# A change to a kernel

A Trainium2 kernel in raw Bass for eight cores. Each change is traced through the code before it is run; then its result is given, and at the end why.

## The inputs

From the reference program:

~~~python
D_MODEL = 2048
BATCH = 1
SEQ = 8192
DEPTH = 1
EPS = 1e-6
MEM_LEN = 256
CHUNK = 128
A_GROUP_DIM = 128
A_GROUPS = D_MODEL // A_GROUP_DIM
A_WIDTH = A_GROUPS * A_GROUP_DIM
QK_NOPE = 128
QK_ROPE = 64
V_DIM = 128
MLA_HEADS = D_MODEL // V_DIM
Q_LORA = 512
KV_LORA = 512
MLA_WIDTH = MLA_HEADS * V_DIM
QK_DIM = QK_NOPE + QK_ROPE
ROPE_THETA = 10000.0
Q_BLOCK = 128
MEM_HEADS = 4
MEM_HEAD_DIM = D_MODEL // MEM_HEADS
MEM_WIDTH = MEM_HEADS * MEM_HEAD_DIM
N_BRANCH = 3
BRANCH_WIDTH = D_MODEL
IN_SIZES = (A_WIDTH, A_WIDTH, A_WIDTH,
            Q_LORA, KV_LORA, QK_ROPE, MLA_WIDTH,
            MEM_WIDTH, MEM_WIDTH)
IN_TOTAL = int(sum(IN_SIZES))
IN_SPLITS = [int(o) for o in np.cumsum(IN_SIZES)[:-1]]
kernel_name = "hybrid_gmlp_mla_memory_gated"
def setup_inputs(seed: int = 0) -> dict:
    key = jax.random.key(seed)
    ks = jax.random.split(key, 24)
    f32 = jnp.float32
    L, D = DEPTH, D_MODEL
    def w(k, shape, fan_in):
        return jax.random.normal(k, shape, f32) * (fan_in ** -0.5)
    def gain(k, shape):
        return 1.0 + 0.02 * jax.random.normal(k, shape, f32)
    def bias(k, shape):
        return 0.01 * jax.random.normal(k, shape, f32)
    return {
        "x": jax.random.normal(ks[0], (BATCH, SEQ, D), f32),
        "mem": jax.random.normal(ks[1], (BATCH, MEM_LEN, D), f32),
        "positions": jnp.broadcast_to(jnp.arange(SEQ, dtype=jnp.int32)[None], (BATCH, SEQ)),
        "g_pre": gain(ks[2], (L, D)),
        "w_in": w(ks[3], (L, D, IN_TOTAL), D),
        "a_ln_g": gain(ks[4], (L, A_WIDTH)),
        "a_ln_b": bias(ks[5], (L, A_WIDTH)),
        "a_w_s": w(ks[6], (L, A_GROUPS, CHUNK, CHUNK), CHUNK),
        "a_b_s": gain(ks[7], (L, A_GROUPS, CHUNK)),
        "q_norm_g": gain(ks[8], (L, Q_LORA)),
        "w_uq": w(ks[9], (L, Q_LORA, MLA_HEADS * QK_DIM), Q_LORA),
        "kv_norm_g": gain(ks[10], (L, KV_LORA)),
        "w_ukv": w(ks[11], (L, KV_LORA, MLA_HEADS * (QK_NOPE + V_DIM)), KV_LORA),
        "mem_norm_g": gain(ks[12], (L, D)),
        "w_mem_kv": w(ks[13], (L, D, 2 * MEM_WIDTH), D),
        "w_gate": w(ks[14], (L, D, N_BRANCH * D), D),
        "b_gate": bias(ks[15], (L, N_BRANCH * D)),
        "w_branch": w(ks[16], (L, N_BRANCH, BRANCH_WIDTH, D), BRANCH_WIDTH),
        "w_out": w(ks[17], (L, D, D), D),
        "g_post": gain(ks[18], (L, D)),
    }
~~~

## The kernel

This version passes the check below. Parts that the changes do not touch are left out, as marked.

~~~python
import numpy as np
import concourse.bass as bass
import concourse.mybir as mybir
from concourse.bass_utils import run_bass_kernel_spmd
F32 = mybir.dt.float32
BF16 = mybir.dt.bfloat16
I32 = mybir.dt.int32
AF = mybir.ActivationFunctionType
ALU = mybir.AluOpType
AX = mybir.AxisListType
P = 128
S = 8192
# ... lines 13 to 21 left out
PC = {}
# ... lines 23 to 26 left out
    PC[_name] = _n
# ... lines 28 to 46 left out
def prep_inputs(inp):
# ... lines 48 to 53 left out
    wu, wv, wza, wcq, wckv, wkr, wzb, wqm, wzm = [w_in[:, o[i]:o[i + 1]] for i in range(9)]
# ... lines 55 to 57 left out
    wcQ = np.ascontiguousarray(wcq.reshape(16, P, 512).transpose(1, 0, 2))
# ... lines 59 to 118 left out
class _Op:
    __slots__ = ("eng", "fn", "reads", "writes", "dma", "key", "ndma", "deps", "needed", "token", "waits", "idx")
class Sched:
# ... lines 122 to 136 left out
    def add(self, eng, fn, reads=(), writes=()):
        op = _Op()
        op.eng, op.fn, op.reads, op.writes = eng, fn, self.pages(reads), self.pages(writes)
        op.dma, op.key, op.ndma = False, None, 0
        op.idx = len(self.ops)
        self.ops.append(op)
        return op
    def dma(self, eng, fn, key, n, reads=(), writes=()):
        op = self.add(eng, fn, reads, writes)
        op.dma, op.key, op.ndma = True, key, n
        return op
    def finalize(self):
# ... lines 149 to 166 left out
        for op in self.ops:
            keep = {}
            for i, kind in op.deps.items():
                src = self.ops[i]
# ... lines 171 to 203 left out
    def emit(self, nc, block, sems, final_waits):
        by_eng = {e: [op for op in self.ops if op.eng == e] for e in self.ENGS}
        def run(e, h):
            for op in by_eng[e]:
                for s, v in op.waits:
                    h.wait_ge(sems[s], v)
                if op.dma:
                    op.fn(h, sems["dma:" + op.key])
# ... lines 212 to 233 left out
def build():
# ... lines 235 to 242 left out
    wcQ_d = dt("wcQ", [P, 16, 512], F32, kind="ExternalInput").ap()
# ... lines 244 to 254 left out
    sb = lambda name, shape, dtype: es.enter_context(nc.sbuf_tensor(name, shape, dtype))
# ... lines 256 to 260 left out
    stat = sb("stat", [P, 256], F32)
    ps = es.enter_context(nc.psum_tensor("ps", [P, 8, 512], F32))
    sc = Sched()
# ... lines 264 to 271 left out
    def pair(b):
        return ps[:, b:b + 2, :].rearrange("p b c -> p (b c)")
    def pregs(b, n=2):
        return tuple("ps%d" % (b + i) for i in range(n))
    def mm32(out_pair_b, w3, act3, h, ks):
        ins = None
        for k in ks:
            for half in range(2):
                ins = h.matmul(ps[:, out_pair_b + half, :], w3[:, k, :], act3(k)[:, half * 512:(half + 1) * 512],
# ... lines 281 to 285 left out
    halfpi = stat[:, 255:256]
    def load_piece(idx, dst_ap, region, key):
        def fn(h, sem, idx=idx, dst_ap=dst_ap):
            h.dma_start(out=dst_ap, in_=wts[idx]).then_inc(sem, 16)
        sc.dma("pool", fn, key, 1, writes=(region,))
    class WStream:
# ... lines 292 to 310 left out
        def prefetch(self, n=None):
            self._issue_upto(self.used + (len(self.bufs) if n is None else n))
    cnt_ = {"eb": 0, "sb": 0, "pt": 0, "ob": 0, "mb": 0, "pp": 0, "sg": 0}
# ... lines 314 to 323 left out
    wcq = v3(98, 16, 512)
    for q in range(4):
        place(("wcA", q), 80 + 4.5 * q, 4.5)
    place("wcQ", 98, 16)
    xa = [v3(114 + 16 * i, 16, 512) for i in range(2)]
    sq = v3(146, 16, 512)
    for q in range(4):
        for i in range(2):
            place(("xa", i, q), 114 + 16 * i + 4 * q, 4)
        place(("sq", q), 146 + 4 * q, 4)
# ... lines 334 to 350 left out
    sc.dma("sp", lambda h, sem: h.dma_start(out=small[:], in_=small_d[:, :]).then_inc(sem, 16), "small", 1, writes=("small",))
    posi = stat[:, 128:192].bitcast(I32)
    sc.dma("sp", lambda h, sem: h.dma_start(out=posi, in_=pos_tm[:, :]).then_inc(sem, 16), "posi", 1, writes=("posi",))
    sc.add("dve", lambda h: h.memset(ones[:], 1.0), writes=("ones",))
    sc.add("dve", lambda h: h.memset(halfpi, float(np.pi / 2)), writes=("halfpi",))
    sc.add("dve", lambda h: h.memset(stat[:, 0:128], 1.0), writes=("st0", "st1"))
    def load_xa(u, parts):
        n, b = ORDER[u], u % 2
        per = 16 // parts
        for q in range(parts):
            def fn(h, sem, q=q):
                h.dma_start(out=v2(114 + 16 * b + 16 // parts * q, 512 * per), in_=xaT[n][:, q * per * 512:(q + 1) * per * 512]).then_inc(sem, 16)
            sc.dma("pool", fn, "xa%d_%d" % (b, q), 1, writes=(("xa", b, q),) if parts == 4 else tuple(("xa", b, r) for r in range(4)))
    ORDER = [1, 3, 0, 2, 5, 4, 7, 6, 9, 8, 11, 10, 13, 12, 15, 14]
    for q in range(4):
        def ld(h, sem, q=q):
            h.dma_start(out=wca[:, 4 * q:4 * q + 4, :], in_=wcA_d[:, 4 * q:4 * q + 4, :]).then_inc(sem, 16)
        sc.dma("pool", ld, "wcA%d" % q, 1, writes=(("wcA", q),))
        def ldx(h, sem, q=q):
            h.dma_start(out=v2(114 + 4 * q, 2048), in_=xaT[ORDER[0]][:, q * 2048:(q + 1) * 2048]).then_inc(sem, 16)
# ... lines 371 to 376 stand in the diff
                                                       scalar2=None, op0=ALU.mult), reads=(reg, "small"), writes=(reg,))
    n_t = 2048
    scr = [v2(16 * k + 8, n_t, F32) for k in range(4)]
    for k in range(4):
        place(("scr", k), 16 * k + 8, 8)
    def table_ops(ang, n, a, kf, m, ii, outs):
        ra, rk, rm, ri = [("scr", k) for k in range(4)]
        ops = []
        add = lambda *x, **y: ops.append(lambda: sc.add(*x, **y))
        ang(add, a, ra)
        add("dve", lambda h: h.tensor_scalar(out=ii, in0=a, scalar1=1.0 / TWO_PI, scalar2=None, op0=ALU.mult), reads=(ra,), writes=(ri,))
        add("dve", lambda h: h.tensor_copy(out=kf, in_=ii), reads=(ri,), writes=(rk,))
        add("dve", lambda h: h.scalar_tensor_tensor(out=a, in0=kf, scalar=-C1, in1=a, op0=ALU.mult, op1=ALU.add), reads=(rk, ra), writes=(ra,))
        add("dve", lambda h: h.scalar_tensor_tensor(out=a, in0=kf, scalar=-C2, in1=a, op0=ALU.mult, op1=ALU.add), reads=(rk, ra), writes=(ra,))
        add("dve", lambda h: h.tensor_scalar(out=m, in0=a, scalar1=float(np.pi), scalar2=-TWO_PI, op0=ALU.is_gt, op1=ALU.mult), reads=(ra,), writes=(rm,))
        add("dve", lambda h: h.tensor_tensor(out=a, in0=a, in1=m, op=ALU.add), reads=(ra, rm), writes=(ra,))
        add("dve", lambda h: h.tensor_scalar(out=m, in0=a, scalar1=float(-np.pi), scalar2=TWO_PI, op0=ALU.is_lt, op1=ALU.mult), reads=(ra,), writes=(rm,))
        add("dve", lambda h: h.tensor_tensor(out=a, in0=a, in1=m, op=ALU.add), reads=(ra, rm), writes=(ra,))
        add("dve", lambda h: h.scalar_tensor_tensor(out=kf, in0=a, scalar=-1.0, in1=a, op0=ALU.mult, op1=ALU.min), reads=(ra,), writes=(rk,))
# ... lines 396 to 403 left out
    posf = stat[:, 192:256 - 1]
    tabs = v2(64, 4096, F32).rearrange("p (n s c) -> p n s c", n=16, s=2)
    KPE = tuple(("kpe2", n) for n in range(16))
    v16 = lambda ap: ap.rearrange("p (n c) -> p n c", n=16)
    def ang_all(add, a, ra):
        for half in range(2):
            add("dve", lambda h, half=half: h.tensor_copy(out=stat[:, 192:224], in_=posi[:, half * 32:half * 32 + 32]), reads=("posi",), writes=("posf",))
            add("dve", lambda h, half=half: h.tensor_tensor(out=a[:, half * 1024:(half + 1) * 1024].rearrange("p (b f) -> p b f", f=32),
                                               in0=stat[:, 192:224].unsqueeze(2).broadcast_to([P, 32, 32]),
                                               in1=small[:, SM_IF:SM_IF + 32].unsqueeze(1).broadcast_to([P, 32, 32]), op=ALU.mult),
                reads=("posf", "small"), writes=(ra,))
    tops = table_ops(ang_all, n_t, scr[0], scr[1], scr[2], scr[3].bitcast(I32),
                     [("cos", tabs[:, :, 0, :], v16, slice(0, P), KPE), ("sin", tabs[:, :, 1, :], v16, slice(0, P), KPE)])
# ... lines 417 to 421 left out
    def ang_own(add, a, ra):
        add("sp_dma", None)
        add("dve", lambda h: h.tensor_scalar(out=a, in0=scr[3][:, 0:1024].bitcast(I32), scalar1=invf, scalar2=None, op0=ALU.mult), reads=(("scr", 3), "small"), writes=(ra,))
    half_t = [s[:, 0:1024] for s in scr]
    idv = lambda ap: ap
    qops = [lambda: sc.dma("sp", lambda h, sem: h.dma_start(out=half_t[3].bitcast(I32), in_=pos_own[0:1, :].to_broadcast([P, 1024])).then_inc(sem, 16),
                           "posq", 1, writes=(("scr", 3),))]
    qops += table_ops(ang_own, 1024, half_t[0], half_t[1], half_t[2], half_t[3].bitcast(I32),
                      [("cos", Tq[0:64, :], idv, slice(0, 64), ("Tq0",)), ("ss", Tq[64:128, :], idv, slice(64, 128), ("Tq1",))])[1:]
    XA = lambda b: tuple(("xa", b, q) for q in range(4))
    scale_cq = [True]
    NQ, NQ_ = 2, 2
    def tile_main(u):
        n, xb_ = ORDER[u], u % 2
        own = n % 2 == 0
        p_ = u % 2
        xt = xa[xb_]
        kr = 4 + p_
        st = 40 * p_
        ssq, mt, vals, fs = stat[:, st:st + 5], stat[:, st + 5:st + 10], stat[:, st + 10:st + 20], stat[:, st + 20:st + 30]
        sr = "st%d" % p_
        jk = ("ckvn", n)
        for b in range(4):
            sc.add("act", lambda h, b=b: h.activation(out=sq[:, 4 * b:4 * b + 4, :], in_=xt[:, 4 * b:4 * b + 4, :], func=AF.Square),
                   reads=(("xa", xb_, b),), writes=(("sq", b),))
            if u >= NQ:
                break
        def lat(b, bank, q, is_q):
            def mm(h):
                ins = None
                for k in range(4 * q, 4 * q + 4):
                    xs = xt[:, k, b * 128:(b + 1) * 128]
                    if is_q:
                        ins = h.matmul(ps[:, bank, :], xs, wcq[:, k, :], start=(k == 0), stop=(k == 15))
                    else:
                        h.matmul(ps[:, bank, :], xs, wca[:, k, 0:512], start=(k == 0), stop=(k == 15))
                        ins = h.matmul(ps[:, kr, b * 64:(b + 1) * 64], xs, wca[:, k, 512:576],
                                       start=(k == 0 and (u >= NQ or b == 0)), stop=(k == 15), skip_group_check=(u < NQ))
                return ins
            sc.add("pe", mm, reads=(("xa", xb_, q), "wcQ" if is_q else ("wcA", q)), writes=pregs(bank, 1) + (() if is_q else pregs(kr, 1)))
        def lat_out(slot, bank):
            sc.add("dve", lambda h: h.tensor_copy(out=craw[:, slot, :], in_=ps[:, bank, :]), reads=pregs(bank, 1), writes=(("craw", slot),))
            sc.add("act", lambda h: h.activation(out=ckvn[:, 0, n * 512:(n + 1) * 512], in_=craw[:, slot, :], func=AF.Square, accum_out=ssq[:, slot:slot + 1]),
                   reads=(("craw", slot),), writes=(jk, sr))
        if u < NQ:
            banks = [rot("mb", 4) for _ in range(4)]
            for q in range(4):
                for b in range(4):
                    lat(b, banks[b], q, 0)
                if u == 1 and q == 2:
                    tile_tail(0)
            for b in range(4):
                lat_out(b, banks[b])
            for op in tops[-2:] if u == 0 else ():
# ... lines 476 to 484 stand in the diff
                    for q in range(4):
                        lat(0 if is_q else b, bank, q, is_q)
                    lat_out(slot, bank)
                if b == 1:
                    tile_tail(u - 1)
        if own:
            j = n // 2
            def mm_bc(h):
                ins = None
                for k in range(16):
                    ins = h.matmul(ps[:, kr, 384:512], ones[:], sq[:, k, 0:128], start=(k == 0), stop=(k == 15))
                return ins
            sc.add("pe", mm_bc, reads=tuple(("sq", q) for q in range(4)) + ("ones",), writes=pregs(kr, 1))
        def mm_ms(h):
            ins = None
            for b in range(4):
                for k in range(16):
                    ins = h.matmul(ps[:, kr, 256 + b:257 + b], sq[:, k, b * 128:(b + 1) * 128], ones[:, 0:1], start=(k == 0), stop=(k == 15))
            return ins
        sc.add("pe", mm_ms, reads=tuple(("sq", q) for q in range(4)) + ("ones",), writes=pregs(kr, 1))
        sc.add("dve", lambda h: h.tensor_scalar(out=vals[:, 5:9], in0=ps[:, kr, 256:260], scalar1=1.0 / D, scalar2=EPS, op0=ALU.mult, op1=ALU.add),
               reads=pregs(kr, 1), writes=(sr,))
        sc.add("dve", lambda h: h.tensor_scalar(out=mt, in0=ssq, scalar1=1.0 / 512, scalar2=None, op0=ALU.mult), reads=(sr,), writes=(sr,))
        sc.add("dve", lambda h: h.scalar_tensor_tensor(out=vals[:, 0:4], in0=vals[:, 5:9], scalar=EPS, in1=mt[:, 0:4], op0=ALU.mult, op1=ALU.add), reads=(sr,), writes=(sr,))
        if own:
            sc.add("dve", lambda h: h.scalar_tensor_tensor(out=vals[:, 4:5], in0=vals[:, 5:6], scalar=EPS, in1=mt[:, 4:5], op0=ALU.mult, op1=ALU.add), reads=(sr,), writes=(sr,))
        sc.add("act", lambda h: h.activation(out=vals[:, 0:9], in_=vals[:, 0:9], func=AF.Sqrt), reads=(sr,), writes=(sr,))
        sc.add("dve", lambda h: h.reciprocal(out=fs[:, 0:9], in_=vals[:, 0:9]), reads=(sr,), writes=(sr,))
        for slot in range(5 if own else 4):
            sc.add("dve", lambda h, slot=slot: h.tensor_scalar(out=cn[:, slot, :], in0=craw[:, slot, :], scalar1=fs[:, slot:slot + 1], scalar2=None, op0=ALU.mult),
# ... lines 515 to 520 left out
        sc.add("dve", lambda h: h.tensor_tensor(out=krs.rearrange("p b d c -> p b (d c)"), in0=ps[:, kr, 0:256].rearrange("p (b c) -> p b c", b=4),
                                              in1=fs[:, 5:9].unsqueeze(2).broadcast_to([P, 4, 64]), op=ALU.mult), reads=pregs(kr, 1) + (sr,), writes=("krs",))
        sc.add("dve", lambda h: h.tensor_tensor(out=kra, in0=krs, in1=ct, op=ALU.mult), reads=("krs", kp), writes=("kra",))
        sc.add("dve", lambda h: h.tensor_tensor(out=krb, in0=krs, in1=sn, op=ALU.mult), reads=("krs", kp), writes=("krb",))
# ... lines 525 to 528 left out
    def tile_tail(u):
# ... lines 530 to 534 left out
        tsl = slice(n * 512, (n + 1) * 512)
        for i in range(2):
# ... lines 537 to 542 left out
            sc.add("pe", tr, reads=tuple(("cn", b) for b in range(4)) + ("ident",), writes=pregs(6 + i, 1))
# ... lines 544 to 549 left out
        for kk_ in range(2):
            sc.add("act", lambda h, kk_=kk_: h.activation(out=ckvn[:, kk_, tsl], in_=tb[0][:, kk_ * 512:(kk_ + 1) * 512], func=AF.Copy,
                                                         scale=small[:, SM_KVG + kk_:SM_KVG + kk_ + 1]), reads=pregs(6, 1) + ("small",), writes=(("ckvn", n),))
            sc.add("dve", lambda h, kk_=kk_: h.tensor_scalar(out=ckvn[:, 2 + kk_, tsl], in0=tb[1][:, kk_ * 512:(kk_ + 1) * 512],
                                                            scalar1=small[:, SM_KVG + 2 + kk_:SM_KVG + 3 + kk_], scalar2=None, op0=ALU.mult),
                   reads=pregs(7, 1) + ("small",), writes=(("ckvn", n),))
        sc.add("act", lambda h: h.activation(out=kpe2[:, tsl], in_=kt_[:, 0:512], func=AF.Copy), reads=pregs(kr, 1), writes=(("kpe2", n),))
        if own:
            j = n // 2
            bank = rot("mb", 4)
# ... lines 560 to 566 left out
            for k in range(4):
                sc.add("dve", lambda h, k=k: h.tensor_scalar(out=cqn[:, k, j * 128:(j + 1) * 128], in0=qb[:, k * 128:(k + 1) * 128],
                                                           scalar1=small[:, SM_QNG + k:SM_QNG + k + 1], scalar2=None, op0=ALU.mult),
# ... lines 570 to 575 left out
    VAUG = tuple(("vaug", t) for t in range(16))
# ... lines 577 to 582 left out
        for hf in range(2):
# ... lines 584 to 624 left out
    def q_units(hd, wh, wr):
        units = []
        for half in range(2):
            hs = slice(half * 512, (half + 1) * 512)
# ... lines 629 to 689 left out
    def emit_qk(s):
# ... lines 691 to 709 left out
        sc.add("pe", fn, reads=tuple(sorted({("kT", ke // 4) for ke in s["kes"]})) + tuple(sorted({("kpe2", ke // 4) for ke in s["kes"]}))
               + tuple(("qn", hd % 2, o) for o in (0, 512)) + tuple(("qr", hd % 2, o) for o in (0, 512)),
# ... lines 712 to 718 left out
    def emit_min(s):
        if s["G"] < s["ja"]:
            return
        k0, m, n, pt = s["kes"][0] % 8, len(s["kes"]), s["n"], s["pt"]
        for r in range(2):
            ev = pT[pt][:, r, 0:m * n].rearrange("p (i c) -> p i c", c=n)[:, :, 0:128]
            mv = maskb.rearrange("p (i r) c -> p r i c", r=2)[:, r, k0 // 2:k0 // 2 + m, :]
            sc.add("dve", lambda h, ev=ev, mv=mv: h.tensor_tensor(out=ev, in0=ev, in1=mv, op=ALU.min), reads=(("pT", pt), "maskb"), writes=(("pT", pt),))
    def emit_pv(s):
# ... lines 728 to 741 left out
        sc.add("pe", fn, reads=(("pT", pt),) + tuple(sorted({("vaug", ke // 4) for ke in s["kes"]})), writes=pregs(ob, 1))
        return ob
    def emit_final(s, ob):
# ... lines 745 to 748 left out
        for j in range(nj):
            sc.add("dve", lambda h, j=j: h.tensor_scalar(out=on[f][:, j, :], in0=ov[:, j, 0:128], scalar1=rcp[f][:, j:j + 1], scalar2=None, op0=ALU.mult),
# ... lines 751 to 758 left out
                return ins
            sc.add("pe", fn, reads=(("on", f), "ident"), writes=pregs(b, 1))
            sc.add("dve", lambda h: h.tensor_copy(out=yb[:, hd, ja * 128:(ja + nj) * 128], in_=tb[:, 0:nj * 128]), reads=pregs(b, 1), writes=(("yb", hd),))
        return tr
    for u in range(16):
        if u == 0:
            tile_main(0)
            sc.dma("pool", lambda h, sem: h.dma_start(out=tri[:], in_=tri_d[:, :]).then_inc(sem, 16), "tri", 1, writes=("tri",))
        else:
# ... lines 768 to 775 stand in the diff
            wsh.prefetch()
        if 1 <= u < 6:
            for op in qops[3 * (u - 1):3 * u]:
                op()
    sc.dma("pool", lambda h, sem: h.dma_start(out=v2(161, 1024), in_=mask_d[:, :]).then_inc(sem, 16), "mask", 1, writes=("maskb",))
    sc.add("dve", lambda h: h.memset(vaug[:, :, 128:129], 1.0), writes=VAUG)
    all_steps = []
    for hd in range(NHEAD):
        all_steps += steps_of(hd)
    per_head = len(all_steps) // NHEAD
    n_c = len([s for s in all_steps[:per_head] if s["pi"] == 2])
    n_ab = per_head - n_c
    first_of_pass = {s["i"] for q, s in enumerate(all_steps[:per_head]) if q == 0 or all_steps[q - 1]["last"]}
# ... lines 789 to 801 left out
    HT_KB = [165 + 2 * k for k in range(8)] + [2 * k for k in range(8)]
    hT = lambda k: v2(HT_KB[k], 1024)
    for k in range(16):
        place(("hT", k), HT_KB[k], 2)
    HT = tuple(("hT", k) for k in range(16))
# ... lines 807 to 810 left out
    def load_stg(k):
        i = 8 + k % 2 if k < 8 else k - 8
        sc.dma("sp", lambda h, sem: h.dma_start(out=stg[i], in_=xoT_d[:, k * 1024:(k + 1) * 1024]).then_inc(sem, 16), "stg%d" % i, 1, writes=(("stg", i),))
    def scale_stg(k):
        i = 8 + k % 2 if k < 8 else k - 8
        sc.add("dve", lambda h: h.scalar_tensor_tensor(out=hT(k), in0=stg[i], scalar=small[:, SM_GPRE + k:SM_GPRE + k + 1],
                                                     in1=rstd_o, op0=ALU.mult, op1=ALU.mult), reads=(("stg", i), "rstd_o", "small"), writes=(("hT", k),))
    NEARLY = 8
    MSC = float(512.0 ** -0.5)
    pl_z = []
    for c in range(16):
        pl_z.append(PC["zb"] + c)
# ... lines 823 to 829 stand in the diff
    memn = v3(189, 16, 256)
    place("memn", 189, 8)
    msq = v3(64, 16, 256)
    place("msq", 64, 8)
    kmT = v3(72, 16, 256)
    place("kmT", 72, 8)
    vm = v3(80, 2, 2048)
    place("vm", 80, 8)
    Ah = [v3(88 + 8 * i, 16, 256) for i in range(2)]
    for i in range(2):
        for q in range(8):
            place(("Ah", i, q), 88 + 8 * i + q, 1)
# ... lines 842 to 854 left out
    def next_pair():
        return 2 * rot("pp", 3)
    def single():
        return 6 + rot("sg", 2)
    def proj(ws, act3, act_regs, parts=(range(16),), b=None, later=None):
        w, wr = ws.next()
        w3 = w.rearrange("p (k c) -> p k c", k=16)
        b = next_pair() if b is None else b
        for ks in parts:
            if later is not None and ks.start > 0:
                later.append(lambda ks=ks: sc.add("pe", lambda h: mm32(b, w3, act3, h, ks), reads=(wr,) + tuple(act_regs[ks.start:ks.stop]), writes=pregs(b)))
                continue
            sc.add("pe", lambda h, ks=ks: mm32(b, w3, act3, h, ks), reads=(wr,) + tuple(act_regs[ks.start:ks.stop]), writes=pregs(b))
        return b
# ... lines 869 to 875 left out
    emit_qk(all_steps[0])
    emit_exp(all_steps[0])
    for g, s in enumerate(all_steps):
# ... lines 879 to 889 left out
        if hd == NHEAD - 1:
            if i == 0:
                wsz.prefetch(2)
            if i == n_ab:
                for k in range(NEARLY, 16):
                    load_stg(k)
                wsz.prefetch(NEARLY - 2)
                sc.dma("pool", lambda h, sem: h.dma_start(out=v2(189, 4096), in_=memT[:, :]).then_inc(sem, 16), "memn", 1, writes=("memn",))
            if i >= n_ab + 5 and i - n_ab - 5 < 16 - NEARLY:
                scale_stg(NEARLY + i - n_ab - 5)
        if hd == 0 and i >= 4 and i < 12:
            sl = slice((i - 4) * 128, (i - 3) * 128)
# ... lines 902 to 907 left out
        if g + 1 < len(all_steps):
            emit_qk(all_steps[g + 1])
            emit_exp(all_steps[g + 1])
        emit_min(s)
        goal = min(len(fill), -(-len(fill) * (i - base + 1) // span_))
        while done < goal:
            fill[done]()
            done += 1
        if i == per_head - 1:
            fill, done = [], 0
# ... lines 918 to 926 stand in the diff
        w, wr = wsz.next()
        w3 = w.rearrange("p (k c) -> p k c", k=16)
        bank = single()
        def mm(h):
            ins = None
            for k in range(16):
                ins = h.matmul(ps[:, bank, 0:256], w3[:, k, :], memn[:, k, :], start=(k == 0), stop=(k == 15))
            return ins
        sc.add("pe", mm, reads=(wr, "memn"), writes=pregs(bank, 1))
# ... lines 936 to 942 stand in the diff
               reads=(("yb", c), ("zt", c % 2)), writes=(("yb", c),))
        if c == 0:
            bank = single()
            def mm_ssm(h, bank=bank):
                ins = None
                for k in range(16):
                    ins = h.matmul(ps[:, bank, 0:256], ones[:], msq[:, k, :], start=(k == 0), stop=(k == 15))
                return ins
# ... lines 951 to 953 left out
            sc.add("act", lambda h, bank=bank: h.activation(out=mtmp, in_=ps[:, bank, 0:256], func=AF.Sqrt, bias=EPS, scale=1.0 / D),
                   reads=pregs(bank, 1), writes=(("Ah", 0, 0),))
            sc.add("dve", lambda h: h.reciprocal(out=mrst, in_=mtmp), reads=(("Ah", 0, 0),), writes=(("Ah", 0, 1),))
            for k in range(16):
                sc.add("dve", lambda h, k=k: h.scalar_tensor_tensor(out=memn[:, k, :], in0=memn[:, k, :], scalar=small[:, SM_MEMG + k:SM_MEMG + k + 1],
                                                                  in1=mrst, op0=ALU.mult, op1=ALU.mult),
                       reads=("memn", ("Ah", 0, 1), "small"), writes=("memn",))
# ... lines 961 to 965 left out
    def gate_m(c):
        b = proj(wsz, hT, HT)
        sc.add("act", lambda h: h.activation(out=ym[:, c, :], in_=pair(b), func=AF.Silu), reads=pregs(b), writes=(("ym", c),))
    def mem_v(c):
        grp, kq = c // 4, c % 4
        w, wr = wsz.next()
        w3 = w.rearrange("p (k c) -> p k c", k=4)
        def mm_vm(h):
            ins = None
            for mb in range(2):
                for kk in range(4):
                    ins = h.matmul(ps[:, 6 + mb, :], memn[:, kq * 4 + kk, mb * 128:(mb + 1) * 128], w3[:, kk, :],
                                   start=(kq == 0 and kk == 0), stop=(kq == 3 and kk == 3))
            return ins
        sc.add("pe", mm_vm, reads=(wr, "memn"), writes=pregs(6, 2))
        if kq == 3:
            for mb in range(2):
                sc.add("dve", lambda h, mb=mb: h.tensor_copy(out=vm[:, mb, grp * 512:(grp + 1) * 512], in_=ps[:, 6 + mb, :]),
# ... lines 984 to 991 stand in the diff
        units = []
        for q in range(8):
            def unit(q=q):
                bank = single()
                def mm(h):
                    ins = None
                    for i2 in range(2):
                        fi = 2 * q + i2
                        for dc in range(4):
                            ins = h.matmul(ps[:, bank, i2 * 256:(i2 + 1) * 256], pcs[dc][0][:, fi * 128:(fi + 1) * 128], kmT[:, hm * 4 + dc, :],
                                           start=(dc == 0), stop=(dc == 3))
# ... lines 1003 to 1009 stand in the diff
                           reads=pregs(bank, 1), writes=(("Ah", hm % 2, q),))
            units.append(unit)
        return units
    pms = [v3(104, 2, 1024), v3(197, 2, 1024)]
    for i in range(2):
        for mb in range(2):
            place(("pm", i, mb), (104, 197)[i] + 2 * mb, 2)
    def mem_scores(hm):
# ... lines 1018 to 1031 stand in the diff
        b = next_pair()
        def mm_rs(h):
            ins = None
            for half in range(2):
                for mb in range(2):
                    ins = h.matmul(ps[:, b + half, :], ones[:], pm_[:, mb, half * 512:(half + 1) * 512], start=(mb == 0), stop=(mb == 1))
            return ins
        sc.add("pe", mm_rs, reads=(("pm", hm % 2, 0), ("pm", hm % 2, 1), "ones"), writes=pregs(b))
        for q in range(4):
            sl = slice(q * 256, q * 256 + 256)
            sc.add("dve", lambda h, sl=sl: h.reciprocal(out=rs[:, sl], in_=pair(b)[:, sl]), reads=pregs(b), writes=("rs",))
            for un in units[2 * q:2 * q + 2]:
                un()
    def mem_values(hm):
# ... lines 1046 to 1052 stand in the diff
                for half in range(2):
                    for mb in range(2):
                        ins = h.matmul(ps[:, b + half, :], vm[:, mb, c * 128:(c + 1) * 128], pm_[:, mb, half * 512:(half + 1) * 512],
                                       start=(mb == 0), stop=(mb == 1))
                return ins
            sc.add("pe", mm_ym, reads=(("pm", hm % 2, 0), ("pm", hm % 2, 1), "vm"), writes=pregs(b))
            sc.add("dve", lambda h, b=b, t_=t_: h.tensor_tensor(out=t_, in0=pair(b), in1=rs, op=ALU.mult), reads=pregs(b) + ("rs",), writes=(("tmpb", dc % 2),))
            sc.add("dve", lambda h, c=c, t_=t_: h.tensor_tensor(out=ym[:, c, :], in0=ym[:, c, :], in1=t_, op=ALU.mult),
                   reads=(("ym", c), ("tmpb", dc % 2)), writes=(("ym", c),))
    for un in absorb_units(0):
        un()
    mem_scores(0)
    for un in absorb_units(1):
        un()
    for hm in range(4):
        mem_sums(hm, absorb_units(hm + 2) if hm < 2 else [])
        if hm >= 2:
            for c in range(4 * hm, 4 * hm + 4):
                gate_m(c)
        if hm < 3:
            mem_scores(hm + 1)
        mem_values(hm)
# ... lines 1075 to 1095 left out
    pl_a = [PC["v"] + i for i in range(16)] + [PC["u"] + c for c in range(16)] + [PC["za"] + c for c in range(16)]
    wsa = WStream("wa", RING, pl_a)
    wsa.prefetch()
    sc.dma("pool", lambda h, sem: h.dma_start(out=v2(149, 2048), in_=wsT_d[:, :]).then_inc(sem, 16), "wsTb", 1, writes=("wsTb",))
    for grp in range(4):
        for kq in range(4):
            w, wr = wsa.next()
            w3 = w.rearrange("p (k c) -> p k c", k=4)
            for j in range(8):
                def mm_vt(h, w3=w3, kq=kq, j=j):
                    ins = None
                    for kk in range(4):
                        ins = h.matmul(ps[:, j, :], hT(kq * 4 + kk)[:, j * 128:(j + 1) * 128], w3[:, kk, :],
                                       start=(kq == 0 and kk == 0), stop=(kq == 3 and kk == 3))
                    return ins
                sc.add("pe", mm_vt, reads=(wr,) + HT, writes=pregs(j, 1))
        for j in range(8):
            sc.add("act", lambda h, j=j, grp=grp: h.activation(out=vg[:, j, grp * 512:(grp + 1) * 512], in_=ps[:, j, :], func=AF.Gelu_apprx_tanh),
                   reads=pregs(j, 1), writes=(("vg", j, grp),))
            sc.add("dve", lambda h, j=j, grp=grp: h.bn_stats(out=bsts[:, j, grp, :], in_=vg[:, j, grp * 512:(grp + 1) * 512]),
                   reads=(("vg", j, grp),), writes=("bst",))
    for g in range(16):
        sc.add("dve", lambda h, g=g: h.tensor_tensor(out=wsTb[:, g, :], in0=wsTb[:, g, :], in1=tri[:], op=ALU.mult),
# ... lines 1119 to 1123 left out
    def ld_row(dst, off, key, region):
        sc.dma("sp", lambda h, sem: h.dma_start(out=dst, in_=rows_d[0:1, off:off + 512].to_broadcast([P, 512])).then_inc(sem, 16), key, 1, writes=(region,))
    def ln_units(g):
# ... lines 1127 to 1131 left out
        for j in range(8):
            def unit(j=j):
# ... lines 1134 to 1136 left out
                sc.add("dve", lambda h: h.scalar_tensor_tensor(out=vs, in0=vs, scalar=mvs[:, j, 0:1], in1=lnt[i], op0=ALU.subtract, op1=ALU.mult),
                       reads=(("vg", j, g), "bst", ("lnt", i)), writes=(("vg", j, g),))
                sc.add("dve", lambda h: h.scalar_tensor_tensor(out=vs, in0=vs, scalar=mvs[:, j, 1:2], in1=lnt[i + 1], op0=ALU.mult, op1=ALU.add),
# ... lines 1140 to 1142 left out
    lnu = [un for g in range(4) for un in ln_units(g)]
    for c in range(16):
        b = proj(wsa, hT, HT)
        sc.add("act", lambda h, b=b, c=c: h.activation(out=ya(c), in_=pair(b), func=AF.Gelu_apprx_tanh), reads=pregs(b), writes=(("ya", c),))
        for un in lnu[2 * c:2 * c + 2]:
            un()
    def sp_units(gq):
        units = []
        def unit(j):
# ... lines 1152 to 1154 left out
            def mm(h):
                ins = None
                for gi in range(4):
                    g = gq * 4 + gi
                    ins = h.matmul(ps[:, bank, gi * 128:(gi + 1) * 128], vg[:, j, g * 128:(g + 1) * 128], wsTb[:, g, :], start=True, stop=True)
                return ins
# ... lines 1161 to 1169 left out
    for c in range(16):
# ... lines 1171 to 1173 left out
        sc.add("dve", lambda h, c=c, z=z: h.tensor_tensor(out=ya(c), in0=ya(c), in1=z, op=ALU.mult),
               reads=(("ya", c), ("zt", c % 2)), writes=(("ya", c),))
        for un in spq[0:2]:
            un()
# ... lines 1178 to 1180 left out
    mg = lambda c: v2(64 + 2 * c, 1024)
    for c in range(16):
        place(("mg", c), 64 + 2 * c, 2)
# ... lines 1184 to 1191 left out
    for c in range(16):
        for n in NORD:
            plist += [PC["gate"] + n * 16 + c, PC["branch"] + n * 16 + c]
    plist += [PC["out"] + i for i in range(6)]
# ... lines 1196 to 1198 left out
    for c in range(16):
        for q, n in enumerate(NORD):
            b = proj(ws4, hT, HT)
            sc.add("act", lambda h, b=b, n=n, c=c: h.activation(out=gt, in_=pair(b), func=AF.Sigmoid,
                                                              bias=small[:, SM_BGATE + n * 16 + c:SM_BGATE + n * 16 + c + 1], scale=1.0),
                   reads=pregs(b) + ("small",), writes=("gt",))
            for un in spq[0:2]:
                un()
            spq = spq[2:]
            if c == 0 and q == 1:
                for un in spq:
                    un()
# ... lines 1211 to 1214 left out
            b2 = next_pair()
            def mm_b(h, b2=b2, w3=w3, yfn=yfn):
                ins = None
                for k in range(16):
                    for half in range(2):
                        ins = h.matmul(ps[:, b2 + half, :], w3[:, k, :], yfn(k)[:, half * 512:(half + 1) * 512], start=(k == 0), stop=(k == 15))
                return ins
            sc.add("pe", mm_b, reads=(wr,) + tuple((yname, k) for k in range(16)), writes=pregs(b2))
            if q == 0:
                sc.add("dve", lambda h, b2=b2: h.tensor_tensor(out=acc, in0=pair(b2), in1=gt, op=ALU.mult), reads=pregs(b2) + ("gt",), writes=("acc",))
            else:
                sc.add("dve", lambda h, b2=b2: h.tensor_tensor(out=tmp4, in0=pair(b2), in1=gt, op=ALU.mult), reads=pregs(b2) + ("gt",), writes=("tmp4",))
                if q == 1:
                    sc.add("dve", lambda h: h.tensor_tensor(out=acc, in0=acc, in1=tmp4, op=ALU.add), reads=("acc", "tmp4"), writes=("acc",))
                else:
                    sc.add("dve", lambda h, c=c: h.tensor_tensor(out=mg(c), in0=acc, in1=tmp4, op=ALU.add), reads=("acc", "tmp4"), writes=(("mg", c),))
    wop = [ws4.next() for _ in range(6)]
    for i, k in ((6, 153), (7, 157)):
        place(("wo", i), k, 4)
        load_piece(PC["out"] + i, v2(k, PIECE), ("wo", i), "wo%d" % i)
        wop.append((v2(k, PIECE), ("wo", i)))
    WO_KB = [0, 4, 8, 12, 165, 169, 173, 177]
    for i in range(8, 16):
        place(("wo", i), WO_KB[i - 8], 4)
        load_piece(PC["out"] + i, v2(WO_KB[i - 8], PIECE), ("wo", i), "wo%d" % i)
        wop.append((v2(WO_KB[i - 8], PIECE), ("wo", i)))
    obuf = v3(32, 8, 1024, F32)
    gpb = v2(113, 2048, F32)
    NY = 4
    XO_KB = (121, 129, 189, 197)
    YO_KB = (137, 96, 104, 145)
    xob = [v2(k, 2048, F32) for k in XO_KB]
    yo = [v2(k, 2048, F32) for k in YO_KB]
    junk = v2(161, 1024)
    for j in range(8):
        for g in range(2):
            place(("obuf", j, g), 32 + 4 * j + 2 * g, 2)
    place("gpb", 113, 8)
    for i in range(NY):
        place(("xob", i), XO_KB[i], 8)
        for hf in range(2):
            place(("yo", i, hf), YO_KB[i] + 4 * hf, 4)
    place("junk", 161, 2)
    sc.dma("sp", lambda h, sem: h.dma_start(out=gpb, in_=rows_d[0:1, ROW_GPOST:ROW_GPOST + 2048].to_broadcast([P, 2048])).then_inc(sem, 16),
           "gpb", 1, writes=("gpb",))
    MG = tuple(("mg", c) for c in range(16))
    def load_xob(j):
        sc.dma("sp", lambda h, sem: h.dma_start(out=xob[j % NY], in_=xo_d[j * 128:(j + 1) * 128, :]).then_inc(sem, 16),
               "xob%d" % (j % NY), 1, writes=(("xob", j % NY),))
    def out_mm(j, grp, bank):
        def mm(h):
            ins = None
            for k in range(16):
                ins = h.matmul(ps[:, bank, :], mg(k)[:, j * 128:(j + 1) * 128], wop[grp * 4 + k // 4][0].rearrange("p (k c) -> p k c", k=4)[:, k % 4, :],
                               start=(k == 0), stop=(k == 15))
            return ins
        sc.add("pe", mm, reads=MG + tuple(wop[grp * 4 + q][1] for q in range(4)), writes=pregs(bank, 1))
# ... lines 1272 to 1307 stand in the diff
            load_xob(j + NY)
    sc.finalize()
    sem_names = ["eng:" + e for e in Sched.ENGS] + ["dma:" + k for k in sc.dma_keys]
    sems = {}
    for i, s in enumerate(sem_names):
        sems[s] = es.enter_context(nc.semaphore("s%d" % i))
    final = [("dma:yout%d%d" % (i, hf), 16 * (8 // NY)) for i in range(NY) for hf in range(2)]
    with nc.Block() as block:
        sc.emit(nc, block, sems, final)
# ... lines 1317 to 1327 left out
~~~

## The check

Each version is built for the chip and then run in the instruction-level simulator with its race detector on. The run must end, and the outputs must be finite and agree with the reference within bounds. A version can fail by a data race, a semaphore race, a deadlock, NaN or inf, wrong values, a read of memory that it has not written, or a refusal by the build. The simulator fills memory that was never written with NaN and refuses most reads of bytes that still belong to an earlier tile.

## Change 1, to the kernel above

~~~diff
--- before.py
+++ after.py
@@ -371,6 +371,7 @@
         sc.dma("pool", ldx, "xa0_%d" % q, 1, writes=(("xa", 0, q),))
     sc.dma("pool", lambda h, sem: h.dma_start(out=ident[:], in_=ident_d[:, :]).then_inc(sem, 16), "ident", 1, writes=("ident",))
     load_xa(1, 4)
+    sc.dma("pool", lambda h, sem: h.dma_start(out=wcq[:, :, :], in_=wcQ_d[:, :, :]).then_inc(sem, 16), "wcQ", 1, writes=("wcQ",))
     def scale_w(ks, w_, reg):
         for k in ks:
             sc.add("dve", lambda h, k=k: h.tensor_scalar(out=w_[:, k, :], in0=w_[:, k, :], scalar1=small[:, SM_GPRE + k:SM_GPRE + k + 1],
@@ -476,9 +477,9 @@
                 op()
         else:
             for b in range(4):
-                for q in ((1,), (2,), (3,), ())[b]:
-                    sc.add("act", lambda h, q=q: h.activation(out=sq[:, 4 * q:4 * q + 4, :], in_=xt[:, 4 * q:4 * q + 4, :], func=AF.Square),
-                           reads=(("xa", xb_, q),), writes=(("sq", q),))
+                if b > 0:
+                    sc.add("act", lambda h, b=b: h.activation(out=sq[:, 4 * b:4 * b + 4, :], in_=xt[:, 4 * b:4 * b + 4, :], func=AF.Square),
+                           reads=(("xa", xb_, b),), writes=(("sq", b),))
                 accs = [(b, 0)] + ([(4, 1)] if own and b == (3 if u == NQ_ else 0) else [])
                 for slot, is_q in accs:
                     bank = rot("mb", 4)
@@ -768,8 +769,6 @@
             tile_main(u)
         if u + 2 < 16:
             load_xa(u + 2, 1)
-        if u == 0:
-            sc.dma("pool", lambda h, sem: h.dma_start(out=wcq[:, :, :], in_=wcQ_d[:, :, :]).then_inc(sem, 16), "wcQ", 1, writes=("wcQ",))
         if u == 1:
             scale_w(range(16), wcq, "wcQ")
         if u == 2:
@@ -823,7 +822,7 @@
         if c >= 4 and c < 12:
             pl_z += [PC["memk"] + 2 * (c - 4), PC["memk"] + 2 * (c - 4) + 1]
     for i in range(8):
-        pl_z += [PC["memv"] + 2 * i, PC["zm"] + i, PC["memv"] + 2 * i + 1]
+        pl_z += [PC["memv"] + 2 * i, PC["memv"] + 2 * i + 1, PC["zm"] + i]
     pl_z += [PC["qm"] + i for i in range(16)] + [PC["zm"] + 8 + i for i in range(8)]
     RING = (181, 185, 16, 20, 24, 28)
     wsz = WStream("wz", RING + (153, 157, 161), pl_z)
@@ -918,9 +917,14 @@
         if g in pend:
             pend.pop(g)()
         for s in ([all_steps[g - 1]] if g else []) + ([s] if g + 1 == len(all_steps) else []):
+            if g + 1 == len(all_steps) and s is all_steps[g]:
+                rest_z = []
+                zb0 = proj(wsz, hT, HT, (range(8), range(8, 12), range(12, 16)), 4, rest_z)
             ob = emit_pv(s)
             if s["last"]:
                 pend[g + 2] = emit_final(s, ob)
+    for un in rest_z:
+        un()
     for g in sorted(pend):
         pend[g]()
     def mem_k(c):
@@ -936,7 +940,7 @@
         sc.add("act", lambda h: h.activation(out=kmT[:, c, :], in_=ps[:, bank, 0:256], func=AF.Copy), reads=pregs(bank, 1), writes=("kmT",))
     sc.add("dve", lambda h: h.tensor_tensor(out=msq, in0=memn, in1=memn, op=ALU.mult), reads=("memn",), writes=("msq",))
     for c in range(16):
-        b = proj(wsz, hT, HT, (range(8), range(8, 12), range(12, 16)) if c == 0 else (range(16),))
+        b = zb0 if c == 0 else proj(wsz, hT, HT)
         z = zt[c % 2]
         sc.add("act", lambda h, b=b, z=z: h.activation(out=z, in_=pair(b), func=AF.Silu), reads=pregs(b), writes=(("zt", c % 2),))
         sc.add("dve", lambda h, c=c, z=z: h.tensor_tensor(out=yb[:, c, :], in0=yb[:, c, :], in1=z, op=ALU.mult),
@@ -984,8 +988,8 @@
                        reads=pregs(6 + mb, 1), writes=("vm",))
     for c in range(8):
         mem_v(2 * c)
+        mem_v(2 * c + 1)
         gate_m(c)
-        mem_v(2 * c + 1)
     wsq = wsz
     def absorb_units(hm):
         pcs = [wsq.next(q) for q in range(4)]
@@ -1003,7 +1007,7 @@
                     return ins
                 sc.add("pe", mm, reads=tuple(p_[1] for p_ in pcs) + ("kmT",), writes=pregs(bank, 1))
                 dst = Ah[hm % 2][:, 2 * q:2 * q + 2, :].rearrange("p a b -> p (a b)")
-                if q % 2:
+                if True:
                     sc.add("act", lambda h: h.activation(out=dst, in_=ps[:, bank, :], func=AF.Copy, scale=MSC), reads=pregs(bank, 1), writes=(("Ah", hm % 2, q),))
                 else:
                     sc.add("dve", lambda h: h.tensor_scalar(out=dst, in0=ps[:, bank, :], scalar1=MSC, scalar2=None, op0=ALU.mult),
@@ -1018,14 +1022,16 @@
         A_, pm_ = Ah[hm % 2], pms[hm % 2]
         for mb in range(2):
             b = next_pair()
-            def mm_sm(h, mb=mb, b=b):
+            def mm_sm(h, ks, mb=mb, b=b):
                 ins = None
-                for k in range(16):
+                for k in ks:
                     for half in range(2):
                         ins = h.matmul(ps[:, b + half, :], A_[:, k, mb * 128:(mb + 1) * 128], hT(k)[:, half * 512:(half + 1) * 512],
                                        start=(k == 0), stop=(k == 15))
                 return ins
-            sc.add("pe", mm_sm, reads=tuple(("Ah", hm % 2, q) for q in range(8)) + HT, writes=pregs(b))
+            for k0 in (0, 12):
+                ks = range(k0, 12 if k0 == 0 else 16)
+                sc.add("pe", lambda h, f=mm_sm, ks=ks: f(h, ks), reads=tuple(("Ah", hm % 2, q) for q in range(ks.start // 2, ks.stop // 2)) + HT, writes=pregs(b))
             sc.add("act", lambda h, mb=mb, b=b: h.activation(out=pm_[:, mb, :], in_=pair(b), func=AF.Exp), reads=pregs(b), writes=(("pm", hm % 2, mb),))
     def mem_sums(hm, units):
         pm_ = pms[hm % 2]
@@ -1046,7 +1052,7 @@
         pm_ = pms[hm % 2]
         for dc in range(4):
             c = hm * 4 + dc
-            b = next_pair()
+            b = next_pair() if dc < 3 else 6
             t_ = tmpb[dc % 2]
             def mm_ym(h, c=c, b=b):
                 ins = None
@@ -1272,36 +1278,51 @@
     oss = stat[:, 0:32]
     for j in range(NY):
         load_xob(j)
-    for grp in range(2):
+    def out_part(j, grp, bank, ks):
+        def mm(h):
+            ins = None
+            for k in ks:
+                ins = h.matmul(ps[:, bank, :], mg(k)[:, j * 128:(j + 1) * 128], wop[grp * 4 + k // 4][0].rearrange("p (k c) -> p k c", k=4)[:, k % 4, :],
+                               start=(k == 0), stop=(k == 15))
+            return ins
+        sc.add("pe", mm, reads=tuple(("mg", k) for k in ks) + tuple({wop[grp * 4 + k // 4][1]: None for k in ks}), writes=pregs(bank, 1))
+    def out_sq(j, grp, bank):
+        sc.add("act", lambda h: h.activation(out=junk[:, 0:512], in_=ps[:, bank, :], func=AF.Square, accum_out=oss[:, 4 * j + grp:4 * j + grp + 1]),
+               reads=pregs(bank, 1), writes=pregs(bank, 1) + ("junk", "oss"))
+    def out_mul(j, grp, bank):
+        cs = slice(grp * 512, (grp + 1) * 512)
+        dst, reg = (obuf[:, j, cs], ("obuf", j, grp)) if grp < 2 else (yo[j % NY][:, cs], ("yo", j % NY, 1))
+        sc.add("dve", lambda h: h.tensor_tensor(out=dst, in0=ps[:, bank, :], in1=gpb[:, cs], op=ALU.mult), reads=pregs(bank, 1) + ("gpb",), writes=(reg,))
+    for ks in (range(12), range(12, 16)):
         for j in range(8):
-            bank = (grp * 8 + j) % 8
-            out_mm(j, grp, bank)
-            sc.add("dve", lambda h, j=j, grp=grp, bank=bank: h.tensor_copy(out=obuf[:, j, grp * 512:(grp + 1) * 512], in_=ps[:, bank, :]),
-                   reads=pregs(bank, 1), writes=(("obuf", j, grp),))
-            sc.add("act", lambda h, j=j, grp=grp: h.activation(out=junk[:, 0:512], in_=obuf[:, j, grp * 512:(grp + 1) * 512], func=AF.Square,
-                                                             accum_out=oss[:, 4 * j + grp:4 * j + grp + 1]),
-                   reads=(("obuf", j, grp),), writes=("junk", "oss"))
+            out_part(j, 0, j, ks)
+            if ks.start:
+                out_sq(j, 0, j)
+                out_mul(j, 0, j)
+    for j in range(8):
+        out_mm(j, 1, j)
+        out_sq(j, 1, j)
+        out_mul(j, 1, j)
     for j in range(8):
         b = 2 * (j % 4)
         pj = j % NY
         for half in range(2):
             out_mm(j, 2 + half, b + half)
-            sc.add("act", lambda h, j=j, half=half, b=b: h.activation(out=junk[:, 0:512], in_=ps[:, b + half, :], func=AF.Square,
-                                                                    accum_out=oss[:, 4 * j + 2 + half:4 * j + 3 + half]),
-                   reads=pregs(b + half, 1), writes=("junk", "oss"))
+            out_sq(j, 2 + half, b + half)
+            if half == 0:
+                out_mul(j, 2, b)
         c8, c10 = 64 + j, 80 + j
         sc.add("dve", lambda h, j=j, c8=c8: h.reduce_sum(out=stat[:, c8:c8 + 1], in_=oss[:, 4 * j:4 * j + 4], axis=AX.X), reads=("oss",), writes=(("o8", j),))
+        out_mul(j, 3, b + 1)
         sc.add("act", lambda h, c8=c8: h.activation(out=stat[:, c8:c8 + 1], in_=stat[:, c8:c8 + 1], func=AF.Sqrt, bias=EPS, scale=1.0 / D),
                reads=(("o8", j),), writes=(("o8", j),))
         sc.add("dve", lambda h, c8=c8, c10=c10: h.reciprocal(out=stat[:, c10:c10 + 1], in_=stat[:, c8:c8 + 1]), reads=(("o8", j),), writes=(("o10", j),))
         for hf in range(2):
             hs = slice(hf * 1024, hf * 1024 + 1024)
-            src = obuf[:, j, :] if hf == 0 else pair(b)
-            sc.add("dve", lambda h, src=src, hs=hs, pj=pj, c10=c10: h.scalar_tensor_tensor(out=yo[pj][:, hs], in0=src, scalar=stat[:, c10:c10 + 1], in1=gpb[:, hs],
-                                                                                   op0=ALU.mult, op1=ALU.mult),
-                   reads=(("obuf", j, 0), ("obuf", j, 1), ("o10", j), "gpb") + (pregs(b) if hf else ()), writes=(("yo", pj, hf),))
-            sc.add("dve", lambda h, hs=hs, pj=pj: h.tensor_tensor(out=yo[pj][:, hs], in0=yo[pj][:, hs], in1=xob[pj][:, hs], op=ALU.add),
-                   reads=(("yo", pj, hf), ("xob", pj)), writes=(("yo", pj, hf),))
+            src = obuf[:, j, :] if hf == 0 else yo[pj][:, hs]
+            sc.add("dve", lambda h, src=src, hs=hs, pj=pj, c10=c10: h.scalar_tensor_tensor(out=yo[pj][:, hs], in0=src, scalar=stat[:, c10:c10 + 1], in1=xob[pj][:, hs],
+                                                                                   op0=ALU.mult, op1=ALU.add),
+                   reads=(("obuf", j, 0), ("obuf", j, 1), ("o10", j), ("xob", pj), ("yo", pj, hf)), writes=(("yo", pj, hf),))
             sc.dma("sp", lambda h, sem, j=j, pj=pj, hs=hs: h.dma_start(out=y_d[j * 128:(j + 1) * 128, hs], in_=yo[pj][:, hs]).then_inc(sem, 16),
                    "yout%d%d" % (pj, hf), 1, reads=(("yo", pj, hf),))
         if j + NY < 8:
~~~

### Trace

1. The diff in order, without judgement:
   - The `wcQ` DMA moves from after `tile_main(0)` to after `load_xa(1, 4)` (pool queue, SBUF 98 to 114 KiB).
   - The squares for parts 1 to 3 of `sq` move one `b` later in tiles `u >= NQ`.
   - `pl_z` becomes memv, memv, zm, and the `mem_v` and `gate_m` calls are reordered.
   - The first `zb` projection goes into the last attention step, on PSUM banks 4 and 5, with two parts deferred in `rest_z`. The `c == 0` trip uses `zb0`.
   - All absorb copies go to ACT.
   - `mm_sm` is split into k 0..11 and 12..15.
   - `mem_values` uses bank 6 for `dc == 3`.
   - The output stage is rewritten with `out_part`, `out_sq` and `out_mul`.

2. `wcQ`. Does the earlier write hit live bytes? `wcA` covers 80 + 4.5*4 = 98, `wcQ` 98 to 114, `xa` starts at 114, `tabs` ends at 80 and `scr` at 64. The key `wcQ` still has one DMA. `scale_w(range(16), wcq, "wcQ")` stays at `u == 1`, and the first `is_q` read comes in tile 2. The scale therefore lies after the load and before the read.

3. Squares. Part 0 is squared at the head of the tile, where `break` stops after `b == 0`. The new loop emits part 1 at b=1, part 2 at b=2 and part 3 at b=3. `mm_bc` and `mm_ms` name all four `("sq", q)` and are emitted after the loop, so each part has a writer. The next `load_xa` into the same buffer follows `tile_main`, so the reads come first.

4. `pl_z`. For c=0 the calls are `mem_v(0)`, `mem_v(1)`, `gate_m(0)`, and the list gives memv+0, memv+1, zm+0. For c=7 they are `mem_v(14)`, `mem_v(15)`, `gate_m(7)` against memv+14, memv+15, zm+7. The `vm` group on banks 6 and 7 stays open from kq=0 to 3. `gate_m` takes `next_pair()`, which is 0, 2 or 4, so it never touches those banks.

5. `zb0`, consumption order. The first entry of `pl_z` is `PC["zb"] + 0`. The inserted `proj` makes the first `wsz.next()`, and the loop skips it at c=0, so the sequence of pieces does not change. `range(8)` is emitted at once. Parts 8..11 and 12..15 satisfy `ks.start > 0` and are appended with `ks` bound by default. `w3`, `wr` and `b` are locals of that one call. `start` is true at k=0 and `stop` at k=15, and the parts run in list order on PE. `rest_z` is created in the last trip, before its loop.

6. Are the activations ready? `scale_stg(8..15)` is emitted at i = n_ab+5 .. n_ab+12, in the body before the inserted call. If those trips did not all exist, some `hT` would have no writer in the earlier version either. The first part names only HT[0:8]. Each deferred part names its own tiles.

7. Do banks 4 and 5 collide with attention? The loop is `emit_pv(all_steps[g-1])`, then the first part of `zb0`, then `emit_pv` of the last step, then `rest_z`, then the pending finals. The Silu of `zb0` comes after them all. Were `ob` or the transpose bank of `emit_final` 4 or 5, values would be lost although every access is ordered through `pregs`. The lines that pick these banks are left out, so a collision is not shown.

8. Weight buffers at the early `next()`. The ring holds 181, 185, 16, 20, 24, 28, then 153, 157, 161, and `wsz.prefetch(NEARLY - 2)` fills the first six. If `next()` issues the rest, 161 covers `maskb`. The last `emit_min(s)` is emitted before this point, and the page tracking orders that read before the DMA write. Whether 153 or 157 holds `pT` or `vaug` data that the last `emit_pv` reads, and what `next()` issues, is in left-out lines. This stays a residual risk and not a finding.

9. The rotation after `zb0`. c=1 takes pair 0, c=2 pair 2, c=3 pair 4. The Silu of c=0 is emitted before the c=3 matmul, so `zb0` is read before banks 4 and 5 are reused. `mem_k` and the `ssm` sum use 6 and 7.

10. Absorb and scores. ACT reads PSUM and writes SBUF with a Copy and scale, a form already used for odd q. Unit q writes rows 2q and 2q+1 of `Ah`. k 0..11 therefore needs q 0..5 and k 12..15 needs q 6..7, which are `range(0, 6)` and `range(6, 8)`. The lambda binds `f` and `ks`, and `mm_sm` binds `mb` and `b`. Both parts precede the Exp.

11. `mem_values`, bank 6. `pair(6)` is banks 6 and 7, inside the 8. The matmul and its reader are emitted together, and `single()` users name the same `ps6` or `ps7`. The `vm` accumulation ended before.

12. Output, first column group. k 0..11 runs for j 0..7 into banks 0..7, then 12..15 finishes each. Eight groups are open, one per bank. The Trainium skill's PSUM page says a `first_mm` clears only the bank it writes, so a start in bank 1 leaves bank 0 accumulating. The parts read `wop[0..2]`, then `wop[3]`, and the right `mg` tiles.

13. ACT and DVE on one bank. The same page makes overlapping reads by two engines a collision. `out_sq` declares `writes=pregs(bank, 1) + ("junk", "oss")`, so the following `out_mul`, which reads that bank, must wait for ACT. The next matmul into the bank writes it after the `out_mul` read. For j=0 and j=4, which share banks 0 and 1, `out_mul(0, 2, 0)` and `out_mul(0, 3, 1)` precede the j=4 matmuls.

14. Output buffers. grp 0 and 1 go to `obuf[:, j, cs]` with columns 0..1023. grp 2 writes columns 1024..1535 and grp 3 1536..2047 of `yo`, both inside region `("yo", pj, 1)`. At j=4 these writes follow the j=0 yout DMA, which reads that region, so the tracker orders them. `gpb` is loaded before the first `out_mul` in program order. Each `out_mul` has one PSUM input.

15. The arithmetic. `oss` still sums squares of the raw result, four columns per j. The product with `gpb` is scaled by the reciprocal and `xob` is added, which equals the old formula. hf=0 reads `obuf` and hf=1 works in place at equal addresses. `load_xob(j + NY)` follows both reads, and the yout count per key stays 2, matching 32.

16. Weighing: every printed access has a writer, an order and a consumer in sequence. The riskiest new access is the early `zb0` on banks 4 and 5. Its stream order closes by `b = zb0 if c == 0 else proj(wsz, hT, HT)`, while the attention bank choice stays unseen. The forecast is a pass, with silent wrong values as the main alternative.

Verdict before the run: it passes the check (chance of passing: 77 in 100).

### Result

The version passed the check.

## Why change 1 passed

A near version failed with a data race:

~~~text
PsumBankConflict: PSUM bank conflict (core 0): DVE READ(ps) and the earlier Activation READ(ps) both use PSUM bank 0, partitions 0-31, and nothing orders them: the earlier instruction is Activation instruction #1064 and engine DVE is only synchronized with Activation instructions through #1063.
Prior Instruction I-30680 : ACT Activation out=[dt.bfloat16@AR_set+82432:[[104960, 128], [1, 512]], dt.float32@stat_set:[[256, 128], [1, 1]]] in=[dt.float32@ps_set:[[4096, 128], [1, 512]], 0, 1, 0] func=ActivationFunctionType.Square  update:S[s1]++1
[cut]
~~~

From that version to this one:

~~~diff
--- before.py
+++ after.py
@@ -1287,8 +1287,9 @@
             return ins
         sc.add("pe", mm, reads=tuple(("mg", k) for k in ks) + tuple({wop[grp * 4 + k // 4][1]: None for k in ks}), writes=pregs(bank, 1))
-    def out_evict(j, grp, bank):
+    def out_sq(j, grp, bank):
+        sc.add("act", lambda h: h.activation(out=junk[:, 0:512], in_=ps[:, bank, :], func=AF.Square, accum_out=oss[:, 4 * j + grp:4 * j + grp + 1]),
+               reads=pregs(bank, 1), writes=pregs(bank, 1) + ("junk", "oss"))
+    def out_mul(j, grp, bank):
         cs = slice(grp * 512, (grp + 1) * 512)
-        sc.add("act", lambda h: h.activation(out=junk[:, 0:512], in_=ps[:, bank, :], func=AF.Square, accum_out=oss[:, 4 * j + grp:4 * j + grp + 1]),
-               reads=pregs(bank, 1), writes=("junk", "oss"))
         dst, reg = (obuf[:, j, cs], ("obuf", j, grp)) if grp < 2 else (yo[j % NY][:, cs], ("yo", j % NY, 1))
         sc.add("dve", lambda h: h.tensor_tensor(out=dst, in0=ps[:, bank, :], in1=gpb[:, cs], op=ALU.mult), reads=pregs(bank, 1) + ("gpb",), writes=(reg,))
@@ -1297,8 +1298,10 @@
             out_part(j, 0, j, ks)
             if ks.start:
-                out_evict(j, 0, j)
+                out_sq(j, 0, j)
+                out_mul(j, 0, j)
     for j in range(8):
         out_mm(j, 1, j)
-        out_evict(j, 1, j)
+        out_sq(j, 1, j)
+        out_mul(j, 1, j)
     for j in range(8):
         b = 2 * (j % 4)
@@ -1306,7 +1309,10 @@
         for half in range(2):
             out_mm(j, 2 + half, b + half)
-            out_evict(j, 2 + half, b + half)
+            out_sq(j, 2 + half, b + half)
+            if half == 0:
+                out_mul(j, 2, b)
         c8, c10 = 64 + j, 80 + j
         sc.add("dve", lambda h, j=j, c8=c8: h.reduce_sum(out=stat[:, c8:c8 + 1], in_=oss[:, 4 * j:4 * j + 4], axis=AX.X), reads=("oss",), writes=(("o8", j),))
+        out_mul(j, 3, b + 1)
         sc.add("act", lambda h, c8=c8: h.activation(out=stat[:, c8:c8 + 1], in_=stat[:, c8:c8 + 1], func=AF.Sqrt, bias=EPS, scale=1.0 / D),
                reads=(("o8", j),), writes=(("o8", j),))
~~~

The version was most likely to break in the rewritten output stage. There `out_sq` (ACT) and `out_mul` (DVE) both read the same PSUM bank straight after the matmul. The Trainium skill's PSUM page counts two engines on one bank and quadrant as a collision, reads against reads included, and the message applies the same rule.

The near version's run shows what prevents it. Its `out_evict` declared the Square with `reads=pregs(bank, 1), writes=("junk", "oss")`, and the multiply with `reads=pregs(bank, 1) + ("gpb",)`. Neither wrote a PSUM region, so nothing made DVE wait. The message reports this: DVE READ(ps) and the earlier Activation READ(ps) in bank 0, with DVE synchronized only through Activation #1063 and the Square being #1064. The Square reads `ps` at offset 0 and puts its sum at `stat` offset 0, which is column `4 * j + grp` = 0, so it is the one of `out_evict(0, 0, 0)`. The cut message does not print the DVE instruction, which is likely the multiply of the same call.

This version gives `out_sq` `writes=pregs(bank, 1) + ("junk", "oss")`. A declared write followed by a read of the same region makes an edge, so `out_mul` waits for the Square. The kernel before the change needed no such line. Its grp 0 and 1 Squares read `obuf`, not PSUM, and its late DVE read of `pair(b)` followed the Squares through `oss`, `("o8", j)` and `("o10", j)`.

The trace in hindsight. The forecast was right. Step 13 decided it: it quotes the declared bank write and draws the ACT to DVE edge from it. Step 16 ranks `zb0` on banks 4 and 5 as riskiest, while the near run failed in the output stage. Step 5 states start and stop for `mm32` and step 9 the rotation order; both rest on left-out lines. Steps 7 and 8 left open the banks of `emit_pv` and `emit_final`, and the ring buffers at the early `wsz.next()`. The pass shows only that nothing was reported in the simulator and that the outputs agree within bounds; it does not settle either, and it shows nothing about the chip, which was not run.

To carry over. When a change lets two engines read one PSUM bank directly, check that the dependency tracker gets an edge between the two reads, since two declared reads give none; here a declared bank write on the first reader supplies it.
